# A change to a kernel

A Trainium2 kernel in raw Bass. Each change is traced through the code before it is run; then its result is given, and at the end why.

## The inputs

From the reference program:

~~~python
D_MODEL = 1024
BATCH = 1
SEQ = 512
DEPTH = 2
CHUNK = 64
EPS = 1e-6
NEG_INF = -1e30
ATTN_HEADS = 8
ATTN_KV_HEADS = 2
ATTN_GROUP = ATTN_HEADS // ATTN_KV_HEADS
ATTN_HEAD_DIM = 64
ATTN_WIDTH = ATTN_HEADS * ATTN_HEAD_DIM
ATTN_KV_WIDTH = ATTN_KV_HEADS * ATTN_HEAD_DIM
WINDOW = 128
WINDOW_CHUNKS = WINDOW // CHUNK
BAND = WINDOW_CHUNKS * CHUNK
NUM_BUCKETS = 32
MAX_DISTANCE = 128
POOL_WIDTH = D_MODEL // 2
POOL_WINDOWS = (2, 4, 8, 16)
POOL_GROUPS = len(POOL_WINDOWS)
POOL_GROUP_DIM = POOL_WIDTH // POOL_GROUPS
SSM_WIDTH = D_MODEL
SSM_HEAD_DIM = 64
SSM_HEADS = SSM_WIDTH // SSM_HEAD_DIM
SSM_GROUPS = 4
SSM_HEADS_PER_GROUP = SSM_HEADS // SSM_GROUPS
SSM_STATE = 128
SSM_CONV = 4
SSM_CHUNK = CHUNK
SSM_CONV_DIM = SSM_WIDTH + 2 * SSM_GROUPS * SSM_STATE
N_BRANCHES = 3
IN_WIDTH = sum(IN_SPLITS)
kernel_name = "hybrid_gated_streaming_block"
_drawn_inputs = setup_inputs
def setup_inputs(seed: int = 0) -> dict:
    key = jax.random.key(seed)
    ks = jax.random.split(key, 24)
    f32 = jnp.float32
    def nrm(k, shape, sc):
        return jax.random.normal(k, shape, f32) * sc
    dt0 = jnp.exp(jax.random.uniform(ks[12], (DEPTH, SSM_HEADS), f32, float(np.log(1e-3)), float(np.log(1e-1))))
    return {
        'x': nrm(ks[0], (BATCH, SEQ, D_MODEL), 1.0),
        'c': nrm(ks[1], (BATCH, D_MODEL), 1.0),
        'w_ada': nrm(ks[2], (DEPTH, D_MODEL, 3 * D_MODEL), 0.5 * D_MODEL ** -0.5),
        'b_ada': nrm(ks[3], (DEPTH, 3 * D_MODEL), 0.02),
        'norm_w': 1.0 + nrm(ks[4], (DEPTH, D_MODEL), 0.02),
        'w_in': nrm(ks[5], (DEPTH, D_MODEL, IN_WIDTH), D_MODEL ** -0.5),
        'rel_bias': nrm(ks[6], (NUM_BUCKETS, ATTN_HEADS), 0.5),
        'attn_sinks': nrm(ks[7], (DEPTH, ATTN_HEADS), 1.0),
        'pool_w': nrm(ks[8], (DEPTH, POOL_GROUPS, POOL_GROUP_DIM, POOL_GROUP_DIM), POOL_GROUP_DIM ** -0.5),
        'pool_scale': 1.0 + nrm(ks[9], (DEPTH, POOL_WIDTH), 0.1),
        'conv_w': nrm(ks[10], (DEPTH, SSM_CONV, SSM_CONV_DIM), SSM_CONV ** -0.5),
        'conv_b': nrm(ks[11], (DEPTH, SSM_CONV_DIM), 0.02),
        'dt_bias': dt0 + jnp.log(-jnp.expm1(-dt0)),
        'a_log': jnp.log(jax.random.uniform(ks[13], (DEPTH, SSM_HEADS), f32, 1.0, 16.0)),
        'd_skip': 1.0 + nrm(ks[14], (DEPTH, SSM_HEADS), 0.1),
        'ssm_norm_w': 1.0 + nrm(ks[15], (DEPTH, SSM_WIDTH), 0.02),
        'w_pa': nrm(ks[16], (DEPTH, ATTN_WIDTH, D_MODEL), ATTN_WIDTH ** -0.5),
        'w_pb': nrm(ks[17], (DEPTH, POOL_WIDTH, D_MODEL), POOL_WIDTH ** -0.5),
        'w_pc': nrm(ks[18], (DEPTH, SSM_WIDTH, D_MODEL), SSM_WIDTH ** -0.5),
        'w_out': nrm(ks[19], (DEPTH, D_MODEL, D_MODEL), D_MODEL ** -0.5),
        'final_norm_w': 1.0 + nrm(ks[20], (D_MODEL,), 0.02),
    }
def setup_inputs(seed=0):
    import zlib
    import numpy as np
    out = dict(_drawn_inputs(seed))
    spreads = {}
    factors = {'norm_w': 6.944,
     'rel_bias': 4.758,
     'attn_sinks': 8.0,
     'pool_scale': 4.02,
     'conv_b': 64.0,
     'd_skip': 200.0,
     'ssm_norm_w': 192.149,
     'final_norm_w': 27.304,
     'a_log': 2.864}
    for name, (base, spread) in spreads.items():
        noise = np.random.default_rng([zlib.crc32(name.encode()), seed]).standard_normal(out[name].shape)
        drawn = base * np.exp(spread * noise) if base else spread * noise
        out[name] = __import__('jax').numpy.asarray(drawn.astype(out[name].dtype))
    for name, factor in factors.items():
        out[name] = (out[name] * factor).astype(out[name].dtype)
    return out
~~~

## The kernel

This version passes the check below. Parts that the changes do not touch are left out, as marked.

~~~python
from contextlib import ExitStack
import numpy as np
import concourse.bass as bass
from concourse import mybir
F32 = mybir.dt.float32
F32R = mybir.dt.float32r
ALU = mybir.AluOpType
ACT = mybir.ActivationFunctionType
AX_X = mybir.AxisListType.X
ds = bass.ds
P = 128
SEQ, D, DEPTH = 512, 1024, 2
CHUNK = 64
PAIR = 2 * CHUNK
PAIRS = SEQ // PAIR
KT = D // P
EPS = 1e-6
HEADS, KV, HD = 8, 2, 64
# ... lines 19 to 21 left out
BUCKETS, MAX_DIST = 32, 128
PW = D // 2
BT_ = PW // P
SH, SG, SP_, SN = 16, 4, 64, 128
HPG = SH // SG
CONV = 4
CONV_DIM = D + 2 * SG * SN
CT = CONV_DIM // P
# ... lines 30 to 40 left out
def rel_buckets():
    rel = np.arange(-(2 * CHUNK - 1), CHUNK)
    half = BUCKETS // 2
# ... lines 44 to 52 left out
class Chain:
    def __init__(self, eng, sem):
        self.eng, self.sem, self.n = eng, sem, 0
    def link(self, ins):
        ins.then_inc(self.sem, 1)
        self.n += 1
        self.eng.wait_ge(self.sem, self.n)
def build(nc, x, c, w_ada, b_ada, norm_w, w_in, rel_bias, attn_sinks, pool_w, pool_scale, conv_w, conv_b, dt_bias,
# ... lines 61 to 70 left out
    with ExitStack() as ctx:
        def sb(name, shape, dt=F32):
            return ctx.enter_context(nc.sbuf_tensor(name, shape, dt))
        def sem(name):
            return ctx.enter_context(nc.semaphore(name))
        def sem2(name):
            return [sem(f"{name}{b}") for b in range(2)]
# ... lines 78 to 84 left out
        w_lo = sb("w_lo", [P, 2, KT, P], F32R)
        xbc = sb("xbc", [P, CT, SEQ])
        zs = sb("zs", [P, KT, SEQ])
        big = sb("big", [P, 10 * SEQ + 16])
# ... lines 89 to 106 stand in the diff
        eps = sb("eps", [P, 1])
        sm = sb("sm", [P, 5, HEADS])
        icnt = sb("icnt", [P, BT_, 16])
        buf_r, buf_d, buf_w, buf_x, buf_s = (tmp[:, 1024 * i:1024 * (i + 1)] for i in range(5))
        buf_b = tmp[:, 5120:5632]
        qkv = big[:, 0:10 * SEQ].rearrange("p (t n) -> p t n", n=SEQ)
# ... lines 113 to 119 stand in the diff
        dt_lo = y_lo[:, 0:1, 0:DTW].rearrange("p a n -> p (a n)")
        k_swap = buf_b
        v_tok = buf_x[:, 0:512].rearrange("p (t n) -> p t n", n=P)
        v_mix = buf_x[:, 512:1024].rearrange("p (t n) -> p t n", n=P)
# ... lines 124 to 130 stand in the diff
        psB = ctx.enter_context(nc.psum_tensor("psB", [P, 1024], F32))
        psC = ctx.enter_context(nc.psum_tensor("psC", [P, 1024], F32))
        psC0, psC1 = psC[:, 0:512], psC[:, 512:1024]
        s_raw, s_split = sem2("raw_loaded"), sem2("w_split")
        s_hi = sem2("w_hi_done")
        s_tile, s_evac = sem2("tile_product"), sem2("tile_evacuated")
# ... lines 137 to 146 left out
        s_gsl, s_gsu, s_gsm = sem2("gate_slab_loaded"), sem2("gate_slab_used"), sem("gate_summed")
# ... lines 148 to 150 left out
        s_glog, s_gseed, s_gread = sem("group_log"), sem("group_seed"), sem("group_mean_read")
        rms = tuple(sem(f"rms_{n}") for n in ("mean", "root", "done", "spread"))
        s_h32, s_hhi, s_h = sem("h_f32"), sem("h_hi_done"), sem("h_ready")
        s_dtp, s_dtx, s_dte, s_dtu, s_dtl = (sem(n) for n in ("dt_product", "dt_biased", "dt_exp", "dt_one_plus",
                                                              "dt_log"))
        s_acum, s_ea, s_dg = sem("acum_done"), sem("exp_acum"), sem("decay_diag")
        s_dtT, s_dtc = sem("dt_transposed"), sem("dt_tokens")
        s_ksw = sem("k_swapped")
        s_vT, s_vx = sem("v_transposed"), sem("v_tokens")
        s_sc, s_nm, s_ex, s_pr = sem("scores"), sem("neg_max"), sem("probs_exp"), sem("probs_normed")
# ... lines 161 to 171 stand in the diff
        s_yb32, s_ybh, s_yb = sem("yb_f32"), sem("yb_hi_done"), sem("yb_ready")
        s_ych, s_yc = sem("yc_hi_done"), sem("yc_ready")
# ... lines 174 to 177 left out
        def at(buf, i):
            if isinstance(i, int):
                return buf[:, i]
            return buf[:, ds(i, 1)].rearrange("p a n -> p (a n)")
# ... lines 182 to 186 left out
        def heads_of(buf, h, n):
            return buf.rearrange("p (h n) -> p h n", h=h, n=n)
# ... lines 189 to 201 left out
        def _(sp):
# ... lines 203 to 210 left out
            for l in range(DEPTH):
                for first, src in ((V_BADA, b_ada), (V_NORM, norm_w), (V_PSC, pool_scale), (V_CB, conv_b),
                                   (V_SNW, ssm_norm_w)):
                    rows = src[l].rearrange("(a p) -> a p", p=P)
# ... lines 215 to 218 left out
            with nc.allow_non_contiguous_dma("three tables of 32 values"):
                for i, src in enumerate((dt_bias, a_log, d_skip)):
                    sp.dma_start(hpar[:, i, :], src.rearrange("l h -> h l")).then_inc(s_small, 16)
            sp.dma_start(sm[:, 0:DEPTH, :], attn_sinks.unsqueeze(0).broadcast_to([P, DEPTH, HEADS])
                         ).then_inc(s_small, 16)
            sp.dma_start(stage_rel, rel_bias).then_inc(s_small, 16)
            sp.dma_start(stage_hot, onehot).then_inc(s_small, 16)
            sp.dma_start(icnt[:, :, :], inv_count.unsqueeze(0).broadcast_to([P, BT_, 16])).then_inc(s_small, 16)
            for q in range(1, QUADS):
                slabs(q)
            sp.wait_ge(s_bndc, 1)
            sp.dma_start(band.rearrange("h (q r) -> h q r", r=BANDW),
                         stage_band.unsqueeze(1).broadcast_to([HEADS, CHUNK, BANDW])).then_inc(s_bndw, 16)
            sp.wait_ge(s_bndw, 16)
            def load(l, u, b, w, col, kt=KT):
                sp.wait_ge(s_split[b], (l * COUPLES + u) * 2)
                sp.dma_start(raw[:, b, 0:kt, :],
                             w[ds(l, 1), :, :, ds(col, P)].rearrange("a p k n -> (a p) k n")).then_inc(s_raw[b], 16)
            def section(l, first, n, w, col):
                for j in range(0, n // 2):
                    for b in range(2):
                        load(l, first + j, b, w, (j * 2 + b) * P + col)
                        if first == U_Z:
                            sp.wait_ge(s_gsu[b], l * (KT // 2) + j)
                            sp.dma_start(gate_slab[b], w_ada_t[ds(l, 1), ds(j * 2 + b, 1), :, 2 * D:3 * D]
                                         .rearrange("a k p n -> (a k p) n")).then_inc(s_gsl[b], 16)
            for l in range(DEPTH):
                sp.wait_ge(s_dts, l)
                sp.dma_start(dtraw[:, :].rearrange("p (k n) -> p k n", n=SH),
# ... lines 248 to 254 stand in the diff
                                   ap=[[BANDW - 1, CHUNK], [2 * CHUNK * BANDW, BT_], [1, CHUNK]])
                    dst = heads_of(buf_s[par * CHUNK:(par + 1) * CHUNK, :], HEADS, P)
                    sp.dma_start(dst[:, e * BT_:(e + 1) * BT_, half * CHUNK:(half + 1) * CHUNK], skew
                                 ).then_inc(s_bias, 16)
# ... lines 259 to 274 stand in the diff
                for m in range(0, KT):
                    load(l, m + U_C, 0, w_in_t, m * P + (COL_GL + 2 * D))
# ... lines 277 to 279 left out
        def _(pool):
            filled = [0]
            def alone(ins):
                ins.then_inc(s_c0, 1)
                filled[0] += 1
                pool.wait_ge(s_c0, filled[0])
            nc.gpsimd.memset(eps[:, :], EPS)
            alone(nc.gpsimd.memset(ident[:, :], 0.0))
# ... lines 288 to 303 stand in the diff
                for b in range(2):
                    pool.wait_ge(s_sq, j * 2 + (b + 1))
                    nc.gpsimd.tensor_tensor(sum_sq, sum_sq, misc[:, b, :], ALU.add).then_inc(s_sum, 1)
# ... lines 307 to 317 left out
            for l in range(DEPTH):
# ... lines 319 to 321 left out
                nc.gpsimd.tensor_copy(dt_hi[:, 0:KT * SH], dtraw[:, :]).then_inc(s_dth, 1)
                pool.wait_ge(s_dth, l + 1)
                nc.gpsimd.tensor_tensor(dt_lo[:, 0:KT * SH], dtraw[:, :], dt_hi[:, 0:KT * SH].bitcast(F32),
                                        ALU.subtract).then_inc(s_dts, 1)
# ... lines 326 to 336 left out
        def _(pe):
            def mm(o, a, b_, start=True, stop=True):
                return nc.tensor.matmul(o, a, b_, start=start, stop=stop)
# ... lines 340 to 350 left out
            def h_tile(l, u, b, ready=None):
                tile(l, u, b, h_hi, h_lo, ready=ready)
# ... lines 353 to 397 left out
            def scores(l, p):
                pe.wait_ge(s_nm, l * PAIRS + p)
                for h in range(HEADS):
                    i, e, kv = h // 2, h % 2, h // GROUP
                    c0 = (e * BT_ + i) * P
                    rows = slice(e * HD, (e + 1) * HD)
# ... lines 404 to 417 left out
            def pv(l, p):
                pe.wait_ge(s_pTc, l * PAIRS + p + 1)
                pT = buf_w.rearrange("p (e v i a q) -> p e v i a q", e=2, v=KV, i=2, a=2)
                o = psC0.rearrange("p (a v n) -> p a v n", a=2, v=KV)
                for par in range(2):
                    for kv in range(KV):
                        for e in range(2):
# ... lines 425 to 492 stand in the diff
                for g in range(SG):
                    for t in range(2):
                        last = mm(psC1[:, g * P:(g + 1) * P], ones[:, :],
                                  buf_x[:, (2 * g + t) * P:(2 * g + t + 1) * P], t == 0, t == 1)
                last.then_inc(s_yn, 1)
            for l in range(DEPTH):
# ... lines 499 to 501 left out
                for k in range(KT):
                    for b in range(2):
                        if b == 0:
                            pe.wait_ge(s_h, l * KT + k + 1)
# ... lines 506 to 511 left out
                for k in range(KT):
                    cut = slice(k * SH, k * SH + P)
# ... lines 514 to 529 left out
                pe.wait_ge(s_dg, l + 1)
                for t in range(PAIRS):
# ... lines 532 to 539 stand in the diff
                    u = U_XBC + 2 * p
                    scores(l, p)
                    h_tile(l, u, 0)
# ... lines 543 to 547 left out
                        pe.wait_ge(s_dtc, l + 1)
                        pe.wait_ge(s_vx, l + 1)
# ... lines 550 to 575 stand in the diff
                    h_tile(l, u + 2, 0)
                    norm_mm(l, p)
                    tile(l, u + 2, 1, y_hi, y_lo, 0, BT_)
                pe.wait_ge(s_yb, (l + 1) * PAIRS)
# ... lines 580 to 602 left out
        def _(act):
            def f(o, i, func, **kw):
                return nc.scalar.activation(o, i, func, **kw)
# ... lines 606 to 635 left out
            for l in range(DEPTH):
# ... lines 637 to 650 left out
                f(buf_d[0:SH, 512:1024], buf_d[0:SH, 0:512], ACT.Abs).then_inc(s_act, 1)
                act.wait_ge(s_act, l + 1)
                f(buf_w[0:SH, 0:512], buf_d[0:SH, 512:1024], ACT.Exp, scale=-1.0).then_inc(s_dte, 1)
# ... lines 654 to 656 left out
                f(buf_r[0:SH, 0:512], buf_w[0:SH, 512:1024], ACT.Ln).then_inc(s_dtl, 1)
                for b in range(2):
                    evac(2, b, qkv[:, 4 + b], ACT.Copy)
                act.wait_ge(s_evac[0], l * COUPLES + 3)
                for e in range(2):
# ... lines 662 to 668 stand in the diff
                def evac_z(j, b):
                    act.wait_ge(s_tile[b], l * COUPLES + j + (U_Z + 1))
                    f(at(zs, j * 2 + b), main[b][:, :], ACT.Silu).then_inc(s_evac[b], 1)
# ... lines 672 to 678 left out
                for p in range(0, PAIRS):
# ... lines 680 to 687 left out
                    def conv_silu(i):
                        b = i % 2
                        act.wait_ge(s_evac[b], l * COUPLES + p * 2 + (U_XBC + i // 2 + 1))
                        f(at(xbc, p * 4 + i), cvb[:, b, :], ACT.Silu).then_inc(s_xbc, 1)
# ... lines 692 to 697 left out
                    f(sm[:, 3, :], sm[:, 3, :], ACT.Exp).then_inc(s_ex, 1)
# ... lines 699 to 703 left out
                    f(buf_w, psB[:, :], ACT.Copy).then_inc(s_pTc, 1)
# ... lines 705 to 707 left out
                for p in range(0, PAIRS):
                    u = p * MIX + U_MIX
                    def sigmoid(m):
                        w_hi_part(l, u + (2 + m), 0)
                        act.wait_ge(s_tile[0], l * COUPLES + u + (2 + m))
# ... lines 713 to 728 stand in the diff
                    act.wait_ge(s_yz, l * PAIRS + p + 1)
                    f(buf_x.rearrange("p (i n) -> p i n", n=PAIR), xbc[:, 0:KT, ds(p * PAIR, PAIR)], ACT.Square,
                      scale=(D // SG) ** -0.5).then_inc(s_ysq, 1)
                    act.wait_ge(s_yb32, l * PAIRS + p + 1)
                    f(at(y_hi, p + BT_), buf_b, ACT.Copy).then_inc(s_ybh, 1)
                    sigmoid(1)
                    act.wait_ge(s_yn, l * PAIRS + p + 1)
                    f(g_log, psC1, ACT.Ln, bias=eps[:, 0:1]).then_inc(s_glog, 1)
                    act.wait_ge(s_glog, l * PAIRS + p + 1)
                    f(g_inv, g_log, ACT.Exp, scale=-0.5).then_inc(s_gseed, 1)
# ... lines 739 to 742 left out
                def yc_hi(k):
                    f(at(y_hi, k), at(xbc, k), ACT.Copy, scale=lcol[:, ds(k + V_SNW, 1)]).then_inc(s_ych, 1)
# ... lines 745 to 785 left out
        def _(dve):
            ch = Chain(dve, s_dve)
            tt, ts_, stt = nc.vector.tensor_tensor, nc.vector.tensor_scalar, nc.vector.scalar_tensor_tensor
# ... lines 789 to 832 left out
            for l in range(DEPTH):
# ... lines 834 to 837 left out
                for j in range(KT // 4):
                    dve.wait_ge(s_h, l * KT + j * 4)
                    for b in range(5):
                        if b < 4:
                            stt(h_tmp[b], at(xT, j * 4 + b), gmod[:, ds(j * 4 + (KT + b), 1)], psC0, ALU.mult,
                                ALU.mult).then_inc(s_h32, 1)
                        if b > 0:
                            dve.wait_ge(s_hhi, l * KT + j * 4 + b)
                            stt(at(h_lo, j * 4 + (b - 1)), h_tmp[b - 1], gmod[:, ds(j * 4 + (b - 1), 1)],
                                at(h_hi, j * 4 + (b - 1)).bitcast(F32), ALU.add, ALU.subtract).then_inc(s_h, 1)
                v, d2 = buf_d[0:SH, 0:512], buf_d[0:SH, 512:1024]
                e_, u_ = buf_w[0:SH, 0:512], buf_w[0:SH, 512:1024]
                ln, acum = buf_r[0:SH, 0:512], buf_r[0:SH, 512:1024]
                dve.wait_ge(s_dtp, l + 1)
                ts_(v, psC0[0:SH, :], hpar[:, 0, ds(l, 1)], None, ALU.add).then_inc(s_dtx, 1)
                dve.wait_ge(s_dte, l + 1)
                ts_(u_, e_, 1.0, None, ALU.add).then_inc(s_dtu, 1)
                dve.wait_ge(s_dtu, l + 1)
                ch.link(stt(d2, u_, -1.0, e_, ALU.add, ALU.subtract))
                ch.link(nc.vector.reciprocal(e_, u_))
                ch.link(tt(d2, d2, e_, ALU.mult))
                dve.wait_ge(s_dtl, l + 1)
# ... lines 860 to 875 stand in the diff
                        dve.wait_ge(s_gsl[b], (l * (KT // 2) + j) * 16 + 16)
                        stt(gate_acc, gate_slab[b], fcol[:, ds(j * 2 + b, 1)], gate_acc, ALU.mult, ALU.add
# ... lines 878 to 884 left out
                nc.vector.memset(v_mix[64:128, 0, :], 0.0).then_inc(s_vx, 1)
                dve.wait_ge(s_gsm, l + 1)
# ... lines 887 to 893 stand in the diff
                def conv_taps(p, i):
# ... lines 895 to 905 left out
                def attention(p):
                    dve.wait_ge(s_ya, l * PAIRS + p)
# ... lines 908 to 915 left out
                    tt(sm[:, 3, :], at(sink, l), sm[:, 0, :], ALU.subtract).then_inc(s_nm, 1)
# ... lines 917 to 926 left out
                    tok = tok_at(p)
                    ch.link(tt(buf_r[:, 0:512].rearrange("p (i a q) -> p i a q", i=BT_, a=2),
                               psC0.rearrange("p (a i q) -> p i a q", a=2, i=BT_),
                               qkv[:, 6:10, tok].rearrange("p i (a q) -> p i a q", a=2), ALU.mult))
                    ch.link(nc.vector.tensor_copy(y_hi[:, 0:BT_, tok], heads_of(buf_r[:, 0:512], BT_, PAIR)))
# ... lines 932 to 982 stand in the diff
                                                         op0=ALU.add, op1=ALU.add))
                    ch.link(tt(pooled, csum[:, 16:16 + SEQ], csum[:, ds(16 - (2 << p), SEQ)], ALU.subtract))
                    few = sm[:, 0:2, :].rearrange("p a h -> p (a h)")
                    ch.link(tt(few, pooled[:, 0:16], at(icnt, p), ALU.mult))
# ... lines 987 to 1007 stand in the diff
                    dve.wait_ge(s_yu, l * PAIRS + p + 1)
                    tt(xbc[:, 0:KT, tok], xbc[:, 0:KT, tok], zs[:, :, tok], ALU.mult).then_inc(s_yz, 1)
                    dve.wait_ge(s_pm, l * PAIRS + p + 1)
                    dve.wait_ge(s_evac[1], l * COUPLES + u + 1)
                    stt(buf_b, psC0, lcol[:, col_at(p + V_PSC)], pgate, ALU.mult, ALU.mult).then_inc(s_yb32, 1)
                    dve.wait_ge(s_ybh, l * PAIRS + p + 1)
                    tt(at(y_lo, p + BT_), buf_b, at(y_hi, p + BT_).bitcast(F32), ALU.subtract).then_inc(s_yb, 1)
# ... lines 1015 to 1017 left out
                    stt(g_tmp, psC1, EPS, g_tmp, ALU.add, ALU.mult).then_inc(s_gread, 1)
                    dve.wait_ge(s_gread, l * PAIRS + p + 1)
# ... lines 1020 to 1026 left out
                def merge(branch, m):
# ... lines 1028 to 1032 left out
                    tt(buf_r[:, 0:512], main[1][:, :], gate, ALU.mult).then_inc(s_evac[1], 1)
# ... lines 1034 to 1089 left out
~~~

## The check

Each version is built for the chip and then run in the instruction-level simulator with its race detector on. The run must end, and the outputs must be finite and agree with the reference within bounds. A version can fail by a data race, a semaphore race, a deadlock, NaN or inf, wrong values, a read of memory that it has not written, or a refusal by the build. The simulator fills memory that was never written with NaN and refuses most reads of bytes that still belong to an earlier tile. The race detector takes semaphore waits and drains, with what follows from them, as order. Queue order serves between TensorE's matmuls and transposes, except in the row-tile case below; on another engine it does not order a compute instruction's write after an earlier compute instruction's read, whatever the distance. It also counts as data races, when nothing orders them, two engines on one PSUM bank and 32-partition quadrant, reads included; two matmuls from different row tiles of one tiling mode into one bank and quadrant; and two Pool instructions in which different Q7 cores both read or both write the same 16 partitions, the cores being counted from each operand's start partition. A wait on an engine's compute instruction covers its earlier compute instructions. Most reads of SBUF or PSUM bytes last written under another tensor's name are refused, padding included.

## Change 1, to the kernel above

~~~diff
--- before.py
+++ after.py
@@ -89,18 +89,16 @@
         tmp = sb("tmp", [P, 5 * 1024 + 512])
         misc = sb("misc", [P, 2, SEQ])
         poolw = sb("poolw", [P, BT_, P])
-        ea = sb("ea", [SH, SEQ])
         ident = sb("ident", [P, P])
         ones = sb("ones", [P, P])
-        tri = sb("tri", [P, CHUNK])
-        later = sb("later", [P, P])
+        tri = sb("tri", [P, P])
         cols = sb("cols", [P, DEPTH, V_ROWS])
         lcol = sb("lcol", [P, V_ROWS + 24 + KT])
         fcol = sb("fcol", [P, 2 * KT])
         mod = sb("mod", [P, DEPTH, 2 * KT])
         dtraw = sb("dtraw", [P, KT * SH])
         dtok = sb("dtok", [P, 2, PAIRS, SH])
-        decb = sb("decb", [P, 2 * PAIRS, SH])
+        decb = sb("decb", [P, PAIRS, SH])
         sink = sb("sink", [P, DEPTH, HEADS])
         hpar = sb("hpar", [SH, 4, DEPTH])
         dskip = sb("dskip", [P, DEPTH, KT])
@@ -113,7 +111,11 @@
         merged = qkv
         csum = big[:, 8 * SEQ:9 * SEQ + 16]
         pgate = big[:, 9 * SEQ + 16:10 * SEQ + 16]
-        dg = buf_d[0:SH, 512:512 + 2 * PAIRS * SH].rearrange("p (c h) -> p c h", h=SH)
+        ea = buf_d[0:SH, 512:1024]
+        dg = buf_w[0:SH, 0:PAIRS * SH].rearrange("p (c h) -> p c h", h=SH)
+        decay = [buf_d, big[:, 6 * SEQ:8 * SEQ]]
+        acum_rows = nc.dram_tensor("acum_rows", [PAIRS, SH, PAIR], F32).ap()
+        exp_rows = nc.dram_tensor("exp_rows", [PAIRS, SH, PAIR], F32).ap()
         gate, pooled = misc[:, 0, :], misc[:, 1, :]
         cvb = misc
         dt_hi = y_hi[:, 0:1, 0:DTW].rearrange("p a n -> p (a n)")
@@ -124,7 +126,7 @@
         gmod = lcol[:, V_ROWS:V_ROWS + 24]
         h_tmp = [t[:, i * 512:(i + 1) * 512] for t in (buf_w, buf_r) for i in range(2)]
         sum_sq = buf_b
-        g_log, g_inv, g_tmp = buf_w[:, 0:512], buf_x[:, 0:512], buf_x[:, 512:1024]
+        g_log, g_inv, g_tmp = buf_r[:, 0:512], buf_x[:, 0:512], buf_x[:, 512:1024]
         gskip = lcol[:, V_ROWS + 24:V_ROWS + 24 + KT]
         main = [ctx.enter_context(nc.psum_tensor(f"main{b}", [P, SEQ], F32)) for b in range(2)]
         psA = ctx.enter_context(nc.psum_tensor("psA", [P, 1024], F32))
@@ -161,11 +163,11 @@
         s_pT, s_pTc, s_pv = sem("probs_transposed"), sem("probsT_copied"), sem("pv_product")
         s_ya = sem("ya_ready")
         s_cv, s_xbc = sem("conv_first_tap"), sem("xbc_ready")
-        s_R, s_diff, s_dec = sem("seg_rhs"), sem("seg_sums"), sem("decay")
-        s_xtr, s_cb, s_btk = sem("x_tokens"), sem("cb_product"), sem("b_tokens")
+        s_rows_out, s_arow, s_erow = sem("rows_written"), sem2("acum_row_loaded"), sem("exp_row_loaded")
+        s_diff, s_dec = sem("acum_diff"), sem("decay")
+        s_xtr, s_cb, s_btr, s_btk = sem("x_tokens"), sem("cb_product"), sem("b_transposed"), sem("b_tokens")
         s_xdt, s_cbm, s_W, s_xds = sem("xdt"), sem("cb_masked"), sem("cb_decayed"), sem("x_decayed")
-        s_E, s_Ec = sem("exp_spread"), sem("exp_spread_copied")
-        s_yo, s_st, s_stz, s_stu = sem("y_off"), sem("states"), sem("state_zeroed"), sem("state_updated")
+        s_yo, s_st, s_stu = sem("y_off"), sem("states"), sem("state_updated")
         s_yd, s_yu, s_yz, s_ysq = sem("y_diag"), sem("y_combined"), sem("y_gated"), sem("y_squared")
         s_yn, s_y = sem("y_norm_product"), sem("y_normed")
         s_pm = sem("pool_product")
@@ -248,7 +250,8 @@
                              w_in_t[ds(l, 1), :, :, COL_DT:COL_DT + SH]
                              .rearrange("a p k n -> (a p) k n")).then_inc(s_dtw, 16)
                 section(l, U_QKV, 6, w_in_t, COL_Q)
-                sp.wait_ge(s_stu, l * 2 * PAIRS)
+                if l > 0:
+                    sp.wait_ge(s_yo, l * (PAIRS - 1))
                 for par, half, e in np.ndindex(2, 2, 2):
                     keys = ((1 - half) if par == 0 else half) * CHUNK
                     skew = bass.AP(tensor=band.tensor, offset=band.offset + e * CHUNK * BANDW + CHUNK - 1 + keys,
@@ -259,16 +262,40 @@
                 sp.wait_ge(s_pm, l * PAIRS)
                 sp.dma_start(poolw[:, :, :], pool_w_t[ds(l, 1)].rearrange("a p g n -> (a p) g n")).then_inc(s_pw, 16)
                 section(l, U_GA, BT_, w_in_t, COL_GA)
+                sp.wait_ge(s_acum, l + 1)
+                sp.dma_start(acum_rows.rearrange("p h n -> h p n"),
+                             buf_r[0:SH, 512:1024].rearrange("h (p n) -> h p n", n=PAIR)).then_inc(s_rows_out, 16)
+                sp.wait_ge(s_ea, l + 1)
+                sp.dma_start(exp_rows.rearrange("p h n -> h p n"), ea.rearrange("h (p n) -> h p n", n=PAIR)
+                             ).then_inc(s_rows_out, 16)
                 sp.wait_ge(s_yc, l * KT)
                 section(l, U_Z, KT, w_in_t, COL_Z)
                 section(l, U_XBC, CT, w_in_t, COL_XBC)
+                def decay_rows(p):
+                    for half in range(2):
+                        first = acum_rows.offset + (p * SH + half * SH // 2) * PAIR
+                        sp.dma_start(decay[half], bass.AP(tensor=acum_rows.tensor, offset=first,
+                                                          ap=[[0, P], [1, SH // 2 * PAIR]])).then_inc(s_arow[half], 16)
                 for p in range(0, PAIRS):
                     u = p * MIX + U_MIX
                     load(l, u, 0, w_in_t, p * P + COL_U)
                     load(l, u, 1, w_in_t, p * P + COL_GP)
+                    if p == 0:
+                        sp.wait_ge(s_rows_out, (l + 1) * 32)
+                        sp.wait_ge(s_ya, (l + 1) * PAIRS)
+                        decay_rows(0)
                     for m in range(2):
                         load(l, u + 1 + m, 0, w_in_t, (p * 2 + m) * P + COL_GL)
                         load(l, u + 1 + m, 1, w_pa_t, (p * 2 + m) * P, BT_)
+                    if p < PAIRS - 1:
+                        sp.wait_ge(s_yd, l * PAIRS + p + 1)
+                        decay_rows(p + 1)
+                        sp.wait_ge(s_yu, l * PAIRS + p + 1)
+                        for e in range(2):
+                            first = exp_rows.offset + ((p + 1) * SH + e) * PAIR
+                            sp.dma_start(buf_w[e * CHUNK:(e + 1) * CHUNK, :].rearrange("q (i n) -> q i n", n=PAIR),
+                                         bass.AP(tensor=exp_rows.tensor, offset=first,
+                                                 ap=[[0, CHUNK], [2 * PAIR, KT], [1, PAIR]])).then_inc(s_erow, 16)
                 for m in range(0, KT):
                     load(l, m + U_B, 0, w_in_t, m * P + (COL_GL + D))
                     load(l, m + U_B, 1, w_pb_t, m * P, BT_)
@@ -288,16 +315,11 @@
             nc.gpsimd.affine_select(out=ident[:, :], in_=ident[:, :], compare_op=ALU.not_equal, fill=1.0,
                                     base=0, pattern=[[-1, P]], channel_multiplier=1).then_inc(s_ident, 1)
             nc.gpsimd.memset(ones[:, :], 1.0)
-            nc.gpsimd.memset(tri[:, :], 0.0)
+            alone(nc.gpsimd.memset(tri[:, :], 0.0))
             nc.gpsimd.memset(y_hi[:, 0, :].bitcast(F32), 0.0)
             nc.gpsimd.memset(y_lo[:, 0, :].bitcast(F32), 0.0)
-            alone(nc.gpsimd.memset(later[:, :], 0.0))
-            for par in range(2):
-                rows = slice(par * CHUNK, (par + 1) * CHUNK)
-                alone(nc.gpsimd.affine_select(out=tri[rows, :], in_=tri[rows, :], compare_op=ALU.is_gt, fill=1.0,
-                                              base=0, pattern=[[-1, CHUNK]], channel_multiplier=1))
-                alone(nc.gpsimd.affine_select(out=later[rows, rows], in_=later[rows, rows], compare_op=ALU.is_ge,
-                                              fill=1.0, base=0, pattern=[[1, CHUNK]], channel_multiplier=-1))
+            alone(nc.gpsimd.affine_select(out=tri[:, :], in_=tri[:, :], compare_op=ALU.is_gt, fill=1.0, base=0,
+                                          pattern=[[-1, P]], channel_multiplier=1))
             pool.sem_inc(s_const, 1)
             alone(nc.gpsimd.memset(sum_sq, 0.0))
             for j in range(0, KT // 2):
@@ -425,68 +447,48 @@
                             v_t = (v_mix if par == 0 else v_tok)[:, p, kv * HD:(kv + 1) * HD]
                             last = mm(o[e * 64:(e + 1) * 64, par, kv, :], v_t, pT[:, e, kv, :, par, :])
                 last.then_inc(s_pv, 1)
-            def seg_sums(l, p):
-                pe.wait_ge(s_R, l * PAIRS + p + 1)
+            def to_tokens(l, p):
+                tok = slice(p * PAIR, (p + 1) * PAIR)
                 pe.wait_ge(s_yu, l * PAIRS + p)
-                for half in range(2):
-                    last = mm(psA[:, half * 512:(half + 1) * 512], later[:, :],
-                              buf_r[:, half * 512:(half + 1) * 512])
-                last.then_inc(s_diff, 1)
+                pe.wait_ge(s_ya, (l + 1) * PAIRS)
                 for i in range(KT):
-                    last = nc.tensor.transpose(psB[:, i * P:(i + 1) * P], xbc[:, i, p * PAIR:(p + 1) * PAIR],
-                                               ident[:, :])
+                    last = nc.tensor.transpose(psB[:, i * P:(i + 1) * P], xbc[:, i, tok], ident[:, :])
                 last.then_inc(s_xtr, 1)
                 pe.wait_ge(s_yb32, l * PAIRS + p)
-                pe.wait_ge(s_gread, l * PAIRS + p)
                 for g in range(SG):
-                    for par in range(2):
-                        tok = slice((2 * p + par) * CHUNK, (2 * p + par + 1) * CHUNK)
-                        mm(psC0[par * 64:(par + 1) * 64, g * 64:(g + 1) * 64], xbc[:, KT + g, tok],
-                           xbc[:, KT + SG + g, tok])
+                    last = mm(psC0[:, g * P:(g + 1) * P], xbc[:, KT + g, tok], xbc[:, KT + SG + g, tok])
+                last.then_inc(s_cb, 1)
+                if p < PAIRS - 1:
+                    pe.wait_ge(s_gread, l * PAIRS + p)
+                    for g in range(SG):
+                        last = nc.tensor.transpose(psC1[:, g * P:(g + 1) * P], xbc[:, KT + g, tok], ident[:, :])
+                    last.then_inc(s_btr, 1)
+            def y_off(l, p):
+                pe.wait_ge(s_xdt, l * PAIRS + p + 1)
+                pe.wait_ge(s_stu, l * (PAIRS - 1) + p)
+                for i in range(KT):
+                    last = mm(psB[:, i * P:(i + 1) * P], buf_s[:, i * P:(i + 1) * P],
+                              xbc[:, KT + SG + i // 2, p * PAIR:(p + 1) * PAIR])
+                last.then_inc(s_yo, 1)
+            def states(l, p):
+                pe.wait_ge(s_xds, l * (PAIRS - 1) + p + 1)
+                pe.wait_ge(s_cbm, l * PAIRS + p + 1)
+                pe.wait_ge(s_btk, l * (PAIRS - 1) + p + 1)
                 for g in range(SG):
-                    last = nc.tensor.transpose(psC1[:, g * P:(g + 1) * P],
-                                               xbc[:, KT + g, p * PAIR:(p + 1) * PAIR], ident[:, :])
-                last.then_inc(s_cb, 1)
-            def exp_spread(l, p):
-                pe.wait_ge(s_dec, l * PAIRS + p + 1)
+                    last = mm(psC[:, g * 256:(g + 1) * 256], buf_b[:, g * P:(g + 1) * P],
+                              buf_r[:, g * 256:(g + 1) * 256])
+                last.then_inc(s_st, 1)
+            def y_diag(l, p):
+                pe.wait_ge(s_xdt, l * PAIRS + p + 1)
+                pe.wait_ge(s_W, l * PAIRS + p + 1)
                 for h in range(SH):
                     i, e = h // 2, h % 2
-                    last = mm(psA[e * 64:(e + 1) * 64, i * P:(i + 1) * P],
-                              ident[0:SH, h:h + 1].broadcast_to([SH, 64]), ea[:, p * PAIR:(p + 1) * PAIR])
-                last.then_inc(s_E, 1)
-            def y_off(l, p, par):
-                if par == 0:
-                    pe.wait_ge(s_xdt, l * PAIRS + p + 1)
-                c_ = 2 * p + par
-                pe.wait_ge(s_stu, l * 2 * PAIRS + c_)
-                for i in range(KT):
-                    last = mm(psB[:, i * P + par * 64:i * P + par * 64 + 64], buf_s[:, i * P:(i + 1) * P],
-                              xbc[:, KT + SG + i // 2, c_ * CHUNK:(c_ + 1) * CHUNK])
-                last.then_inc(s_yo, 1)
-            def states(l, p, par):
-                if par == 0:
-                    pe.wait_ge(s_xds, l * PAIRS + p + 1)
-                    pe.wait_ge(s_cbm, l * PAIRS + p + 1)
-                    pe.wait_ge(s_btk, l * PAIRS + p + 1)
-                rows = slice(par * 64, par * 64 + 64)
-                for g in range(SG):
-                    last = mm(psC[:, g * 256:(g + 1) * 256], buf_b[rows, g * P:(g + 1) * P],
-                              buf_r[rows, g * 256:(g + 1) * 256])
-                last.then_inc(s_st, 1)
-            def y_diag(l, p):
-                pe.wait_ge(s_Ec, l * PAIRS + p + 1)
-                pe.wait_ge(s_W, l * PAIRS + p + 1)
-                for h in range(SH):
-                    for par in range(2):
-                        i, e = h // 2, h % 2
-                        rows = slice(par * 64, par * 64 + 64)
-                        c0 = par * 512 + i * 64
-                        last = mm(psA[e * 64:(e + 1) * 64, c0:c0 + 64],
-                                  buf_x[rows, h * 64:(h + 1) * 64], buf_w[rows, h * 64:(h + 1) * 64])
+                    w_h = decay[h // (SH // 2)][:, h % (SH // 2) * P:(h % (SH // 2) + 1) * P]
+                    last = mm(psA[e * 64:(e + 1) * 64, i * P:(i + 1) * P], buf_x[:, h * 64:(h + 1) * 64], w_h)
                 last.then_inc(s_yd, 1)
             def pool_mm(l, p):
                 pe.wait_ge(s_evac[0], l * COUPLES + U_MIX + p * MIX + 1)
-                pe.wait_ge(s_stu, (l * PAIRS + p + 1) * 2)
+                pe.wait_ge(s_stu, l * (PAIRS - 1) + min(p + 1, PAIRS - 1))
                 mm(psC0, poolw[:, p, :], pooled).then_inc(s_pm, 1)
             def norm_mm(l, p):
                 pe.wait_ge(s_ysq, l * PAIRS + p + 1)
@@ -532,8 +534,8 @@
                     nc.tensor.transpose(psC0[:, t * SH:(t + 1) * SH], buf_d[0:SH, t * P:(t + 1) * P],
                                         ident[0:SH, 0:SH])
                     nc.tensor.transpose(psC0[:, (PAIRS + t) * SH:(PAIRS + t + 1) * SH],
-                                        buf_w[0:SH, 512 + t * P:512 + (t + 1) * P], ident[0:SH, 0:SH])
-                mm(psC0[:, P:2 * P], ones[0:SH, :], buf_d[0:SH, 512:512 + 2 * PAIRS * SH]).then_inc(s_dtT, 1)
+                                        buf_r[0:SH, 512 + t * P:512 + (t + 1) * P], ident[0:SH, 0:SH])
+                mm(psC0[:, P:P + PAIRS * SH], ones[0:SH, :], buf_w[0:SH, 0:PAIRS * SH]).then_inc(s_dtT, 1)
                 pe.wait_ge(s_ksw, (l + 1) * 32)
                 pe.wait_ge(s_yu, l * PAIRS)
                 for p in range(PAIRS):
@@ -550,26 +552,20 @@
                     pv(l, p)
                 for p in range(PAIRS):
                     u = U_MIX + MIX * p
+                    h_tile(l, u, 0)
                     if p == 0:
-                        h_tile(l, u, 0)
                         pe.wait_ge(s_xbc, (l + 1) * CT)
-                        seg_sums(l, p)
-                        h_tile(l, u, 1)
-                        pe.wait_ge(s_stz, l + 1)
-                    else:
-                        seg_sums(l, p)
-                        h_tile(l, u, 0)
-                    exp_spread(l, p)
-                    y_off(l, p, 0)
-                    states(l, p, 0)
-                    h_tile(l, *((u + 1, 0) if p == 0 else (u, 1)))
-                    y_off(l, p, 1)
-                    states(l, p, 1)
+                    to_tokens(l, p)
+                    h_tile(l, u, 1)
                     if p > 0:
-                        h_tile(l, u + 1, 0)
+                        y_off(l, p)
+                        if p < PAIRS - 1:
+                            states(l, p)
+                    h_tile(l, u + 1, 0)
+                    if p == 0:
+                        states(l, p)
                     y_diag(l, p)
                     if p == 0:
-                        pe.wait_ge(s_ya, (l + 1) * PAIRS)
                         pe.wait_ge(s_pw, (l + 1) * 16)
                     tile(l, u + 1, 1, y_hi, y_lo, 0, BT_)
                     pool_mm(l, p)
@@ -662,7 +658,7 @@
                     act.dma_start(k_swap[e * 64:(e + 1) * 64, :],
                                   qkv[(1 - e) * 64:(2 - e) * 64, 4, :]).then_inc(s_ksw, 16)
                 act.wait_ge(s_acum, l + 1)
-                f(ea[:, :], buf_r[0:SH, 512:1024], ACT.Exp).then_inc(s_ea, 1)
+                f(ea, buf_r[0:SH, 512:1024], ACT.Exp).then_inc(s_ea, 1)
                 for j in range(0, BT_ // 2):
                     for b in range(2):
                         evac(j + U_GA, b, at(qkv, j * 2 + (6 + b)), ACT.Silu)
@@ -713,16 +709,14 @@
                         act.wait_ge(s_evac[1], l * COUPLES + u + (1 + m))
                         f(gate, main[0][:, :], ACT.Sigmoid).then_inc(s_evac[0], 1)
                     w_hi_part(l, u, 1)
-                    act.wait_ge(s_diff, l * PAIRS + p + 1)
-                    act.wait_ge(s_yu, l * PAIRS + p)
-                    f(buf_d, psA[:, :], ACT.Exp).then_inc(s_dec, 1)
-                    act.wait_ge(s_cb, l * PAIRS + p + 1)
-                    act.wait_ge(s_yb, l * PAIRS + p)
-                    f(buf_b, psC1, ACT.Copy).then_inc(s_btk, 1)
+                    for half in range(2):
+                        act.wait_ge(s_diff, (l * PAIRS + p) * 2 + half + 1)
+                        f(decay[half], decay[half], ACT.Exp).then_inc(s_dec, 1)
+                    if p < PAIRS - 1:
+                        act.wait_ge(s_btr, l * (PAIRS - 1) + p + 1)
+                        act.wait_ge(s_yb, l * PAIRS + p)
+                        f(buf_b, psC1, ACT.Copy).then_inc(s_btk, 1)
                     w_hi_part(l, u + 1, 0)
-                    act.wait_ge(s_E, l * PAIRS + p + 1)
-                    act.wait_ge(s_xds, l * PAIRS + p + 1)
-                    f(buf_d, psA[:, :], ACT.Copy).then_inc(s_Ec, 1)
                     evac(u, 1, pgate, ACT.Silu, BT_)
                     sigmoid(0)
                     w_hi_part(l, u + 2, 1, BT_)
@@ -860,16 +854,16 @@
                 ch.link(tt(ln, ln, d2, ALU.subtract))
                 ch.link(stt(v, v, 0.0, ln, ALU.max, ALU.add))
                 ts_(u_, v, hpar[:, 3, ds(l, 1)], None, ALU.mult)
-                ch.link(nc.vector.memset(e_[:, 0:CHUNK], 0.0))
-                for c_ in range(2 * PAIRS):
-                    cut = slice(c_ * CHUNK, (c_ + 1) * CHUNK)
-                    last = nc.vector.tensor_tensor_scan(out=acum[:, cut], data0=u_[:, cut], data1=e_[:, 0:CHUNK],
+                ch.link(nc.vector.memset(e_[:, 0:PAIR], 0.0))
+                for c_ in range(PAIRS):
+                    cut = slice(c_ * PAIR, (c_ + 1) * PAIR)
+                    last = nc.vector.tensor_tensor_scan(out=acum[:, cut], data0=u_[:, cut], data1=e_[:, 0:PAIR],
                                                         initial=0.0, op0=ALU.add, op1=ALU.add)
                 last.then_inc(s_acum, 1)
                 dve.wait_ge(s_ea, l + 1)
-                chunk_end = ea[:, :].rearrange("h (c n) -> h c n", n=CHUNK)[:, :, CHUNK - 1]
-                tt(dg, ident[0:SH, 0:SH].unsqueeze(1).broadcast_to([SH, 2 * PAIRS, SH]),
-                   chunk_end.unsqueeze(2).broadcast_to([SH, 2 * PAIRS, SH]), ALU.mult).then_inc(s_dg, 1)
+                chunk_end = ea.rearrange("h (c n) -> h c n", n=PAIR)[:, :, PAIR - 1]
+                tt(dg, ident[0:SH, 0:SH].unsqueeze(1).broadcast_to([SH, PAIRS, SH]),
+                   chunk_end.unsqueeze(2).broadcast_to([SH, PAIRS, SH]), ALU.mult).then_inc(s_dg, 1)
                 ch.link(nc.vector.memset(gate_acc, 0.0))
                 for j in range(KT // 2):
                     for b in range(2):
@@ -887,7 +881,7 @@
                 tt(gmod[:, 2 * KT:3 * KT], psB[:, 0:KT], lcol[:, V_BADA + 2 * KT:V_BADA + 3 * KT], ALU.add)
                 dve.wait_ge(s_dtT, l + 1)
                 nc.vector.tensor_copy(dtok[:, :, :, :].rearrange("p w t h -> p (w t h)"), psC0[:, 0:P])
-                nc.vector.tensor_copy(decb[:, :, :].rearrange("p c h -> p (c h)"), psC0[:, P:2 * P]
+                nc.vector.tensor_copy(decb[:, :, :].rearrange("p c h -> p (c h)"), psC0[:, P:P + PAIRS * SH]
                                       ).then_inc(s_dtc, 1)
                 for b in range(2):
                     dve.wait_ge(s_evac[b], l * COUPLES + U_Z)
@@ -932,51 +926,54 @@
                     tt(y_lo[:, 0:BT_, tok], heads_of(buf_r[:, 0:512], BT_, PAIR), y_hi[:, 0:BT_, tok].bitcast(F32),
                        ALU.subtract).then_inc(s_ya, 1)
                 dve.wait_ge(s_bias, (l + 1) * 128)
+                dve.wait_ge(s_rows_out, (l + 1) * 32)
                 attention(0)
                 for p in range(PAIRS - 1):
                     attention(p + 1)
                 per_head = [P, SH, 64]
-                def seg_rhs(p):
-                    tt(heads_of(buf_r, SH, 64), at(dtok[:, 1], p).unsqueeze(2).broadcast_to(per_head),
-                       tri[:, :].unsqueeze(1).broadcast_to(per_head), ALU.mult).then_inc(s_R, 1)
-                dve.wait_ge(s_ya, (l + 1) * PAIRS)
-                seg_rhs(0)
                 nc.vector.memset(csum[:, 0:16], 0.0)
-                nc.vector.memset(buf_s, 0.0).then_inc(s_stz, 1)
-                dve.wait_ge(s_stz, l + 1)
                 dve.wait_ge(s_xbc, (l + 1) * CT)
                 def mix(p):
                     u = p * MIX + U_MIX
                     tok = tok_at(p)
-                    hv = [heads_of(b_, SH, 64) for b_ in (buf_r, buf_d, buf_x, buf_s)]
-                    r_h, d_h, x_h, s_h_ = hv
+                    r_h, x_h, s_h = (heads_of(b_, SH, 64) for b_ in (buf_r, buf_x, buf_s))
                     def merge_a(m):
                         dve.wait_ge(s_tile[1], l * COUPLES + u + (2 + m))
                         dve.wait_ge(s_evac[0], l * COUPLES + u + (2 + m))
                         tt(at(merged, p * 2 + m), main[1][:, :], gate, ALU.mult).then_inc(s_evac[1], 1)
+                    for half in range(2):
+                        d_h = heads_of(decay[half], SH // 2, PAIR)
+                        dve.wait_ge(s_arow[half], (l * PAIRS + p + 1) * 16)
+                        tt(d_h, d_h, dtok[:, 1, p, half * SH // 2:(half + 1) * SH // 2].unsqueeze(2)
+                           .broadcast_to([P, SH // 2, PAIR]), ALU.subtract).then_inc(s_diff, 1)
                     dve.wait_ge(s_xtr, l * PAIRS + p + 1)
                     dve.wait_ge(s_y, l * PAIRS + p)
-                    tt(x_h, heads_of(psB[:, :], SH, 64),
-                       at(dtok[:, 0], p).unsqueeze(2).broadcast_to(per_head),
-                       ALU.mult).then_inc(s_xdt, 1)
+                    tt(x_h, heads_of(psB[:, :], SH, 64), dtok[:, 0, p].unsqueeze(2).broadcast_to(per_head), ALU.mult
+                       ).then_inc(s_xdt, 1)
                     dve.wait_ge(s_cb, l * PAIRS + p + 1)
                     dve.wait_ge(s_pm, l * PAIRS + p)
-                    cbm = pooled[:, 0:SG * 64]
-                    tt(heads_of(cbm, SG, 64), heads_of(psC0[:, 0:SG * 64], SG, 64),
-                       tri[:, :].unsqueeze(1).broadcast_to([P, SG, 64]), ALU.mult).then_inc(s_cbm, 1)
+                    tt(heads_of(pooled, SG, PAIR), heads_of(psC0, SG, PAIR),
+                       tri[:, :].unsqueeze(1).broadcast_to([P, SG, PAIR]), ALU.mult).then_inc(s_cbm, 1)
+                    for half in range(2):
+                        d_h = heads_of(decay[half], SH // 2, PAIR)
+                        hs = slice(half * SH // 2, (half + 1) * SH // 2)
+                        dve.wait_ge(s_dec, (l * PAIRS + p) * 2 + half + 1)
+                        if p < PAIRS - 1:
+                            dve.wait_ge(s_xdt, l * PAIRS + p + 1)
+                            last = tt(r_h[:, hs], x_h[:, hs], d_h[:, :, PAIR - 1].unsqueeze(2)
+                                      .broadcast_to([P, SH // 2, 64]), ALU.mult)
+                            if half == 1:
+                                last.then_inc(s_xds, 1)
                     dve.wait_ge(s_cbm, l * PAIRS + p + 1)
-                    dve.wait_ge(s_dec, l * PAIRS + p + 1)
-                    dve.wait_ge(s_yd, l * PAIRS + p)
+                    if p < PAIRS - 1:
+                        dve.wait_ge(s_xds, l * (PAIRS - 1) + p + 1)
                     for g in range(SG):
-                        cut = slice(g * 256, (g + 1) * 256)
-                        last = stt(heads_of(buf_w[:, cut], HPG, 64), heads_of(buf_d[:, cut], HPG, 64), 1.0,
-                                   cbm[:, g * 64:(g + 1) * 64].unsqueeze(1).broadcast_to([P, HPG, 64]), ALU.min,
+                        cut = decay[g // 2][:, g % 2 * 512:(g % 2 + 1) * 512]
+                        last = stt(heads_of(cut, HPG, PAIR), heads_of(cut, HPG, PAIR), 1.0,
+                                   pooled[:, g * P:(g + 1) * P].unsqueeze(1).broadcast_to([P, HPG, PAIR]), ALU.min,
                                    ALU.mult)
                     last.then_inc(s_W, 1)
-                    dve.wait_ge(s_xdt, l * PAIRS + p + 1)
-                    dve.wait_ge(s_diff, l * PAIRS + p + 1)
-                    tt(r_h, x_h, d_h[:, :, CHUNK - 1].unsqueeze(2).broadcast_to(per_head), ALU.mult
-                       ).then_inc(s_xds, 1)
+                    dve.wait_ge(s_W, l * PAIRS + p + 1)
                     dve.wait_ge(s_tile[0], l * COUPLES + u + 1)
                     ch.link(nc.vector.tensor_tensor_scan(out=csum[:, 16:16 + SEQ], data0=main[0][:, :],
                                                          data1=csum[:, 0:1].broadcast_to([P, SEQ]), initial=0.0,
@@ -987,21 +984,25 @@
                     ch.link(stt(pooled, pooled, at(icnt, p)[:, 15:16],
                                 main[0][:, :], ALU.mult, ALU.subtract))
                     tt(pooled[:, 0:16], few, main[0][:, 0:16], ALU.subtract).then_inc(s_evac[0], 1)
-                    for par in range(2):
-                        dve.wait_ge(s_st, l * 2 * PAIRS + p * 2 + (par + 1))
-                        ch.link(tt(s_h_, s_h_, at(decb, p * 2 + par).unsqueeze(2).broadcast_to(per_head), ALU.mult))
-                        tt(buf_s, buf_s, psC[:, :], ALU.add).then_inc(s_stu, 1)
-                        dve.wait_ge(s_stu, l * 2 * PAIRS + p * 2 + (par + 1))
                     if p < PAIRS - 1:
-                        seg_rhs(p + 1)
-                    dve.wait_ge(s_yo, l * 2 * PAIRS + p * 2 + 2)
-                    dve.wait_ge(s_Ec, l * PAIRS + p + 1)
-                    ch.link(tt(buf_d, buf_d, psB[:, :], ALU.mult))
-                    dve.wait_ge(s_yd, l * PAIRS + p + 1)
-                    y_d = buf_d.rearrange("p (i a q) -> p i a q", a=2, q=64)
-                    ch.link(tt(y_d, y_d, psA[:, :].rearrange("p (a i q) -> p i a q", a=2, q=64), ALU.add))
+                        dve.wait_ge(s_st, l * (PAIRS - 1) + p + 1)
+                        if p == 0:
+                            nc.vector.tensor_copy(buf_s, psC[:, :]).then_inc(s_stu, 1)
+                        else:
+                            ch.link(tt(s_h, s_h, decb[:, p].unsqueeze(2).broadcast_to(per_head), ALU.mult))
+                            tt(buf_s, buf_s, psC[:, :], ALU.add).then_inc(s_stu, 1)
+                    if p == 0:
+                        dve.wait_ge(s_yd, l * PAIRS + p + 1)
+                        y_sum = psA
+                    else:
+                        dve.wait_ge(s_yo, l * (PAIRS - 1) + p)
+                        dve.wait_ge(s_erow, (l * (PAIRS - 1) + p) * 32)
+                        ch.link(tt(buf_w, buf_w, psB[:, :], ALU.mult))
+                        dve.wait_ge(s_yd, l * PAIRS + p + 1)
+                        ch.link(tt(buf_w, buf_w, psA[:, :], ALU.add))
+                        y_sum = buf_w
                     for i in range(KT):
-                        last = stt(xbc[:, i, tok], xbc[:, i, tok], gskip[:, i:i + 1], buf_d[:, i * P:(i + 1) * P],
+                        last = stt(xbc[:, i, tok], xbc[:, i, tok], gskip[:, i:i + 1], y_sum[:, i * P:(i + 1) * P],
                                    ALU.mult, ALU.add)
                     last.then_inc(s_yu, 1)
                     merge_a(0)
~~~

### Trace

1. Hunks in order.
   - Buffers: `ea` and `later` are dropped, `tri` becomes [P,P] and `decb` [P,4,16]. `ea` moves to `buf_d[0:SH,512:1024]` and `dg` to `buf_w[0:SH,0:64]`. `decay` is `buf_d` plus `big` tiles 6-7. Two DRAM tensors are added, and `g_log` moves to `buf_r`.
   - Semaphores: `s_rows_out`, `s_arow[2]`, `s_erow` and `s_btr` are new. `s_R`, `s_E`, `s_Ec` and `s_stz` go.
   - SP: the bias wait now uses `s_yo`. Two stores, the decay loads and the exp loads are added.
   - Pool: one `tri` select over [P,P].
   - PE: `to_tokens`, `y_off`, `states` and `y_diag` work on 128 tokens, and the dt transposes read `acum`.
   - ACT: in-place exp of `decay`, and the `buf_b` copy for p<3.
   - DVE: scans of 128, a subtraction, masks, the state update and the combine.

2. Pool constants. `alone(...memset(tri))` waits before the select. The select keeps 0 where s-t>0 and fills 1 where t>=s. The CB product has B stationary and C moving, so its rows are s and its columns t; the mask is right. The last `alone` also covers the `y_hi` and `y_lo` memsets before `sem_inc`.

3. Setup per layer. Four scans write `acum` in `buf_r[0:16,512:1024]`, reading zeros in `e_[:,0:128]`. Does `dg` overwrite those zeros too early? DVE waits `s_ea`, which ACT gives after `s_acum`, so the scans are complete. ACT's `ea` overwrites `d2`, whose last reads are linked before `s_acum`. PE reads `acum` and `dg` after `s_dg`. Columns 0-127 of psC0 hold dt and acum, 128-191 the four chunk ends; both copies match. The locations of `gate_acc` and `gate_slab` are in lines left out, so no overlap with `buf_r` can be shown or excluded.

4. DRAM rows. The SP stores read `buf_r` and `ea`; DVE waits `s_rows_out` at 32(l+1) before `attention(0)` reuses them. SP waits for the same full 32 before the first row load, which covers both stores. In layer 1 the stores follow `s_acum`=2. DVE reached that after waiting for all layer-0 arow and erow loads, so rewriting the rows is ordered.

5. Decay loads. For p=0 SP waits `s_ya`=4(l+1), so attention has finished with `buf_d` and tiles 6-7. For p=1..3 it waits `s_yd`=4l+p, after PE's last read of both halves. The counts are 16,32,48,64 per half, matching `(l*PAIRS+p+1)*16`. Offset (p*16+half*8)*128 with 1024 elements is eight heads. `merged` indices 6,7 are written by `merge_a` in p=3 after DVE waited `s_yd`; no further decay load follows in that layer.

6. Exp loads. For p+1=1..3 SP waits `s_yu`, so DVE has finished with `buf_w`. Two loads give 32 per pair; layer 0 waits 32,64,96 and layer 1 starts at 128. Head 2i+e lands in half e, block i, matching `y_off`. Could `g_log` collide? It now lies in `buf_r`. `states` reads `buf_r`, PE then issues `norm_mm`, and ACT waits `s_yn`; the next `r_h` write follows DVE's wait on the seed chain. Part of that chain is in lines left out, but `stt(... g_tmp ...).then_inc(s_gread,1)` and the wait `s_y` follow it.

7. DVE in place. Subtraction gives `s_diff` 1,2 for p=0, ACT exp gives `s_dec` 1,2, and DVE reads column 127 after each. Then `s_xds` is waited before the min/multiply overwrites the halves. For p=3 that read is absent but both `s_dec` waits remain outside the `if`. `pooled` is overwritten after the added `s_W` wait.

8. PSUM.
   - psB: `to_tokens(p)` waits `s_yu`=4l+p for the last `y_off` read, and `y_off` waits `s_xdt`.
   - psC0: the CB write waits `s_yb32`, `states` waits `s_cbm`, and `pool_mm` waits `s_stu` 1,2,3,3. For p=3 `s_evac[0]` covers the CB read.
   - psC1: the B transpose waits `s_gread`, `states` waits `s_btk`. For p=3 `norm_mm` follows `s_ysq`, which follows `s_yz` in mix(3), after `s_gread` of p=2.
   - psA: `y_diag(p)` is behind the `s_yu` wait; `y_sum = psA` at p=0 is read after `s_yd`. That instruction has one PSUM tensor input, legal under the Trainium skill's PSUM page.
   - Each output stays inside one bank.

9. State. At p=0 `tensor_copy` fills `buf_s`; attention is past, since PE waited `s_ya`. For p=1,2 PE issues `y_off` before `states`, so `s_st` covers the read of `buf_s` before the decay multiply. At p=3 only `y_off` runs, with `s_stu`=3(l+1). The layer-1 bias load waits `s_yo`=3, the last reader.

10. Removed waits. ACT lost `s_E` and `s_xds`; could `pgate` land on tile 9 during attention? At p=0 ACT waits `s_btr`, behind PE's `s_ya`. Later, ACT waited `s_yb32` of the previous pair. `csum[:,0:16]` is memset after the attention product was linked. `buf_b` held `k_swap`; `s_btr` again closes it.

11. Deadlock. SP at p=0 issues both loads of couple u, then the rows. PE needs couple u+1 before `y_diag`; SP loads it and u+2 before waiting `s_yd`. The u+2 loads need splits of u+1, which Pool makes after tiles of u, not after `y_diag`. DVE gives `s_evac[0]` before waiting `s_st`, so `states(0)` after `h_tile(u+1,0)` is reachable. `s_yu` of p needs erow loads issued in iteration p-1. No cycle is seen. The SP waits on `s_acum` and `s_ea` stand after the QKV and GA loads, which those need.

12. Values. For s>t the difference acum_t-acum_s is positive. With `a_log` scaled by 2.864, A reaches roughly 2800, so exp overflows to inf in masked cells. Does it spread? `ALU.min` with 1.0 gives 1 before the multiply by 0. Column 127 never has s>t, so `xds` is finite. No 0*inf occurs, and `ea` is at most 1. NaN is not produced; the stated requirement is finite outputs.

13. Precision. The old masked segment sums had no cancellation; now acum over 128 tokens may reach 1e5 or more, where an fp32 step is about 0.01. The diagonal cancels exactly. Neighbouring tokens with small dt in fast-decaying heads can be off by a percent or so. The bounds are not printed, so this remains a possible rather than certain fault.

14. Weighing. No race, miscount or cycle follows from the printed lines. The riskiest new access is the decay load over `buf_d` and tiles 6-7, closed by `sp.wait_ge(s_yd, ...)` and, for p=0, `sp.wait_ge(s_ya, (l + 1) * PAIRS)`. The remaining risks are the masked inf and the cancellation. A pass is the likelier forecast.

Verdict before the run: it passes the check (chance of passing: 68 in 100).

### Result

The version produced NaN or inf.

~~~text
NonfiniteError: dt.float32@tmp_set+1024:[[5632, 128], [1, 1024]]_acted has 62509 nonfinite elements, 47.690582275390625%
~~~

## Trying a fix

Step 12 describes this overflow but calls it harmless. `tmp` is 5632 wide, so `tmp_set+1024` is `buf_d`, `decay[0]`, after `ACT.Exp`; 62509 of 131072 cells are nonfinite, against 65024 with s>t. The later `ALU.min` is too late: the exponent itself must be capped at zero.

~~~diff
--- before.py
+++ after.py
@@ -945,6 +945,7 @@
                         d_h = heads_of(decay[half], SH // 2, PAIR)
                         dve.wait_ge(s_arow[half], (l * PAIRS + p + 1) * 16)
-                        tt(d_h, d_h, dtok[:, 1, p, half * SH // 2:(half + 1) * SH // 2].unsqueeze(2)
-                           .broadcast_to([P, SH // 2, PAIR]), ALU.subtract).then_inc(s_diff, 1)
+                        ch.link(tt(d_h, d_h, dtok[:, 1, p, half * SH // 2:(half + 1) * SH // 2].unsqueeze(2)
+                                   .broadcast_to([P, SH // 2, PAIR]), ALU.subtract))
+                        ts_(decay[half], decay[half], 0.0, None, ALU.min).then_inc(s_diff, 1)
                     dve.wait_ge(s_xtr, l * PAIRS + p + 1)
                     dve.wait_ge(s_y, l * PAIRS + p)
~~~

Both halves now reach `ACT.Exp` at or below zero, so every result lies in 0 to 1; cells with t>=s keep their values. The link orders the clamp after the subtraction, and `s_diff` still rises once per half, now from the last writer. No buffer is added. The remaining risk is step 13: cancellation of large sums may miss the bounds, and a race hidden by the early stop may show. A pass stays likelier. Chance of passing: 77 in 100.

The patched version passed the check.

The pass confirms that capping the exponent removes the nonfinite values and that the cancellation of step 13 stays within the bounds here; the patched version was not run on a chip. It cures the fault at its source and keeps the whole change. It costs one more Vector instruction and one linked wait per half. The later `ALU.min` with 1.0 is now redundant, and no other exp was refused in that run.

## Why change 1 failed

The deciding rule, no nonfinite value in the result of an exp even on the way, comes from the message: the output of the exp itself was refused. Before the change the product of `later` and a right side masked with `tri` protected these lines: for s >= t the sum was empty, so the exponent was 0 and exp gave 1. By the code of the failing version, a chip would likely have given right values (not run).

The trace in hindsight. Step 12 went wrong. It derived the overflow and then asked only whether it spreads, closing with "the stated requirement is finite outputs". That assumed an inf is harmless if a later instruction removes it. What was printed sufficed to see the danger: the factor 2.864, the unmasked `ALU.subtract`, and the removed `later` with the masked right side, which had kept every masked exponent at 0. Step 14 named the masked inf as a remaining risk but ranked it below a pass, although step 12 had made it near certain on every schedule.

The cancellation of step 13 also stands in the patched version, which still subtracts two running sums. That version passed, so the loss stayed within the bounds for these inputs. The failing run stopped at this exp and tested little of the ordering after it; the run of the patched version went through to the end and bears out the forecast of no race, miscount or deadlock.

To carry over. When a change replaces masked segment sums by differences of a running sum, evaluate the exponent on the masked side with the given input scales. Where it can overflow, clamp or mask it before the exp, because a min or mask after it leaves an inf that this simulator reports where it is produced.
